# A change to a kernel

A Trainium2 kernel in Tile. Each change is traced through the code before it is run; then its result is given, and at the end why.

## The inputs

From the reference program:

~~~python
D_MODEL = 1024
BATCH = 1
SEQ = 2048
DEPTH = 1
MEM_LEN = 256
RMS_EPS = 1e-6
RW_HEADS = 8
RW_HEAD_DIM = 64
RW_WIDTH = RW_HEADS * RW_HEAD_DIM
DECAY_LORA = 64
AAA_LORA = 64
LNX_EPS = 64e-5
L2_EPS = 1e-12
SW_HEADS = 8
SW_KV_HEADS = 2
SW_GROUP = SW_HEADS // SW_KV_HEADS
SW_HEAD_DIM = 64
SW_WIDTH = SW_HEADS * SW_HEAD_DIM
SW_KV_WIDTH = SW_KV_HEADS * SW_HEAD_DIM
WINDOW = 128
BLOCK = 128
ROPE_THETA = 10000.0
NEG_INF = -1e30
X_HEADS = 4
X_HEAD_DIM = 128
X_WIDTH = X_HEADS * X_HEAD_DIM
N_BRANCHES = 3
IN_SPLITS = (RW_WIDTH, RW_WIDTH, RW_WIDTH, DECAY_LORA, AAA_LORA, RW_WIDTH,
             SW_WIDTH, SW_KV_WIDTH, SW_KV_WIDTH, SW_WIDTH,
             X_WIDTH, X_WIDTH,
             N_BRANCHES * D_MODEL)
IN_WIDTH = sum(IN_SPLITS)
kernel_name = 'hybrid_rwkv7_swa_sink_memxattn_gated'
~~~

The reference program's inputs, by name, type and shape:

~~~text
x: float32 [1, 2048, 1024]
mem: float32 [1, 256, 1024]
positions: int32 [1, 2048]
norm_g: float32 [1, 1024]
mem_norm_g: float32 [1, 1024]
w_in: float32 [1, 1024, 7552]
mu_rkv: float32 [1, 3, 512]
mu_wa: float32 [1, 2, 64]
w0: float32 [1, 512]
w2: float32 [1, 64, 512]
a0: float32 [1, 512]
a2: float32 [1, 64, 512]
k_k: float32 [1, 512]
k_a: float32 [1, 512]
r_k: float32 [1, 8, 64]
lnx_g: float32 [1, 512]
lnx_b: float32 [1, 512]
q_norm_g: float32 [1, 64]
k_norm_g: float32 [1, 64]
sinks: float32 [1, 8]
xq_norm_g: float32 [1, 128]
xk_norm_g: float32 [1, 128]
w_mem_kv: float32 [1, 1024, 1024]
w_proj_a: float32 [1, 512, 1024]
w_proj_b: float32 [1, 512, 1024]
w_proj_c: float32 [1, 512, 1024]
w_out: float32 [1, 1024, 1024]
~~~

## The kernel

This version passes the check below. Parts that the changes do not touch are left out, as marked.

~~~python
import math
from contextlib import ExitStack
import numpy as np
import concourse.bass as bass
import concourse.tile as tile
from concourse import mybir
F32 = mybir.dt.float32
F32R = mybir.dt.float32r
BF16 = mybir.dt.bfloat16
I32 = mybir.dt.int32
AF = mybir.ActivationFunctionType
ALU = mybir.AluOpType
AX = mybir.AxisListType
PSUM = bass.MemoryType.PSUM
T, D, M = 2048, 1024, 256
TB = 512
NG = 12
NRT = 6
PASSES = 4
RING = 10
C = 64
NC_ = TB // C
EPS = 1e-6
DEC = 0.5 * math.exp(-0.5)
B_R, B_K, B_V, B_WA, B_ZA, B_Q, B_SK, B_SV, B_ZB, B_XQ, B_ZC, B_G = 0, 4, 8, 12, 13, 17, 21, 22, 23, 27, 31, 35
PV = {}
# ... lines 27 to 32 left out
NPV = _n
LAT = {"PE": 200, "DVE": 45, "ACT": 35, "POOL": 80, "SP": 30}
NAMES = {mybir.EngineType.PE: "PE", mybir.EngineType.DVE: "DVE", mybir.EngineType.Activation: "ACT",
         mybir.EngineType.Pool: "POOL", mybir.EngineType.SP: "SP"}
class Step:
    def __init__(self, ins, masks):
        self.ins, self.eng = ins, NAMES[ins.engine]
        self.reads, self.writes = ([self.region(a.bass_ap, masks) for a in aps if getattr(a, "bass_ap", None) is not None]
                                   for aps in (ins.ins, ins.outs))
        self.reads, self.writes = ([r for r in l if r] for l in (self.reads, self.writes))
        self.before, self.after, self.opens, self.end, self.held = set(), [], [], None, set()
        self.bytes = 512 * self.n((self.writes + self.reads)[0]) if self.is_dma() else 0
        getattr(self, "cost_" + ("SP" if self.bytes else self.eng))()
    def is_dma(self):
        return isinstance(self.ins, mybir.InstDMA)
    @staticmethod
    def region(ap, masks):
        t, dims = ap.tensor, tuple(tuple(d) for d in ap.ap)
        if not hasattr(t, "source_name"):
            return None
        if t._space != bass.MemoryType.SB:
            return t.name, 1, 1, dims, t._space == PSUM, ap.dtype
        row = math.prod(list(t.shape)[1:])
        key = dims, ap.offset, row
        if key not in masks:
            p, f = divmod(ap.offset, row)
            m = 1 << f
# ... lines 60 to 62 left out
            masks[key] = sum(1 << q for q in range(p // 32, (p + dims[0][1] - 1) // 32 + 1)), m
        return (t.name, *masks[key], dims, False, ap.dtype)
    def n(self, r):
        return math.prod(d[1] for d in r[3][1:])
# ... lines 67 to 80 left out
    def cost_ACT(self):
        r = self.reads[0]
        self.dur = (170 if r[4] else 206) + 0.83 * self.n(r) + 90 * max(0, len(self.reads) - 1)
        if self.ins.func == AF.Sin:
            self.dur += 1300
        self.busy = self.dur - 85
    def cost_DVE(self):
        r, two = self.reads[0] if self.reads else self.writes[0], sum(self.n(x) > 1 for x in self.reads) > 1
        slow = two or r[4] or type(self.ins).__name__ not in ("InstTensorScalarPtr", "InstTensorCopy", "InstMemset")
        self.dur = 155 + (1.05 if slow else 0.53) * self.n(r) + 30 * (len(self.reads) - 1)
        if getattr(self.ins, "is_tensor_tensor_scan", False):
            self.dur = 150 + 2.1 * self.n(r)
        self.busy = max(60, self.dur - 85)
    def cost_POOL(self):
        n = self.n(self.writes[0])
        two = len(self.reads) > 1
        self.dur = (1300 if n > 256 else 900 if n > 64 else 450 + 150 * n) if two else 180 + 0.8 * n
        self.busy = self.dur + 80
    def cost_SP(self):
        self.dur, self.busy = 2200, 420
def steps(instructions, manual, ahead=1000):
# ... lines 102 to 129 left out
    def __init__(self, bufs):
        self.free, self.queue = [None] * bufs, []
# ... lines 132 to 149 left out
    orders = {e: [] for e in clock}
    missing = {s: len(s.before) for s in todo}
    def seen_by(s, b):
        if b.eng == s.eng:
            return 0 if s.eng == "PE" else b.end + 30
        return b.end + LAT[s.eng]
    def room(s):
        at, s.held = 0.0, set()
        for name in s.opens:
            t = tags[source[name]]
            if t.queue[heads[source[name]]] != name or not t.free:
                return None
            old = t.free[0]
            if old:
                at = max([at] + [seen_by(s, b) for b in last[old].values()])
                s.held = s.held | set(last[old].values())
        return at
    def offer(s):
        at = room(s)
        if at is None:
            parked.add(s)
            ready[s.eng].pop(s, None)
        else:
            parked.discard(s)
            ready[s.eng][s] = max([at] + [seen_by(s, b) for b in s.before])
# ... lines 175 to 179 left out
    for _ in todo:
# ... lines 181 to 186 left out
        at, e = best
# ... lines 188 to 249 left out
def order(tc, manual):
    todo = steps(list(tc.nc.cur_bb.bb.instructions), manual)
    tries = []
    for _ in range(PASSES):
        orders = lay_out(tc, todo)
        tries.append((max(s.end for l in orders.values() for s in l), len(tries), orders))
# ... lines 256 to 258 left out
    orders = min(tries, key=lambda t: t[:2])[2]
    how = mybir.DependencyInfo(mybir.DependencyClass.NoSync, mybir.DependencyReason.DATA)
    for l in orders.values():
        for a, b in zip(l, l[1:]):
            tc.add_manual_dep(b.ins, a.ins.name, how, reason="order")
def build(tc, A, nsb=4):
    nc = tc.nc
    es = ExitStack()
    V, S, G, PE = nc.vector, nc.scalar, nc.gpsimd, nc.tensor
    def pool(name, bufs, **kw):
        return es.enter_context(tc.tile_pool(name=name, bufs=bufs, **kw))
    fp = pool("fp", 1)
    hp = pool("hp", 1)
    wp = pool("wp", RING)
    rp = pool("rp", 1)
# ... lines 274 to 277 left out
    cp = pool("cp", 1)
    xp = pool("xp", 1)
    def g2(dt=F32, shape=(128, TB)):
        return gp_.tile(list(shape), dt, name="g2")
    ps = pool("ps", 1, space=PSUM)
    def mm_ps():
        return ps.tile([128, 512], F32, name="mm", bufs=2)
    def rw_ps():
        return ps.tile([128, 512], F32, name="rw", bufs=2)
    def s_ps():
        return ps.tile([128, 512], F32, name="as_", bufs=2)
    def o_ps():
        return ps.tile([128, 512], F32, name="oo", bufs=1)
    manual = {}
    def behind(later, earlier, done=False):
        manual.setdefault(later.ins.name, []).append(earlier.ins.name)
        tc.add_manual_dep(later.ins, earlier.ins.name, mybir.DependencyInfo(
            mybir.DependencyClass.Sync if done else mybir.DependencyClass.NoSync, mybir.DependencyReason.DATA), reason="order")
    def const(name, shape, src=None):
        t = (bp if name == "ident" else fp if name == "eye32" else cp).tile(shape, F32, name="c_" + name)
        nc.sync.dma_start(t, A[name] if src is None else src)
        return t
# ... lines 300 to 304 left out
    ident = const("ident", [128, 128])
    pv = const("pv", [128, NPV])
    x0 = []
    for h in (0, 2):
        x0.append([])
        for i in (h, h + 1):
            x0[-1].append([])
            for u in range(2):
                xt = g2() if h else rp.tile([128, TB], F32, name="rt", bufs=NRT)
# ... lines 314 to 319 left out
    gmask = cp.tile([128, 128], BF16, name="gmask")
    amask = bp.tile([128, 256], BF16, name="amask")
    def pcol(name, i=0):
        o, w = PV[name]
        return pv[:, o + i:o + i + 1]
    def pcols(name):
        o, w = PV[name]
        return pv[:, o:o + w]
    dv = fp.tile([128, 64], F32, name="dv")
    DV = {}
    def derive(name, w):
        o = sum(x[1] for x in DV.values())
        DV[name] = (o, w)
        return dv[:, o:o + w]
    def dcol(name, i=0):
        return dv[:, DV[name][0] + i:DV[name][0] + i + 1]
    for nm in ("mu_r", "mu_k", "mu_v", "mu_wa"):
# ... lines 337 to 342 left out
    smask = bp.tile([128, TB], BF16, name="smask")
    G.memset(smask, 1.0)
    G.memset(smask.rearrange("p (c t) -> p c t", t=C)[:, :, 0], 0.0)
    mhalf = cp.tile([128, 32], F32, name="mhalf")
    G.memset(mhalf, -0.5)
    def rpow(out, in_, add, scale=1.0):
        if scale == 1.0:
            G.tensor_scalar(out, in_, add, None, op0=ALU.add)
        else:
            G.tensor_scalar(out, in_, scale, add, op0=ALU.mult, op1=ALU.add)
        n = out.shape[-1]
        G.tensor_tensor(out, out, mhalf[:, :n], op=ALU.pow)
    dp = pool("dp", 1, space=bass.MemoryType.DRAM)
    kept = {}
    def wblock(src, key=None):
        w = wp.tile([128, 2, 512], F32R, name="whl")
# ... lines 359 to 361 left out
        raw = wp.tile([128, 512], F32, name="whl")
# ... lines 363 to 365 left out
        if key is not None and nsb > 1:
            kept[key] = dp.tile([128, 2, 512], F32, name=f"k{len(kept)}")
            nc.sync.dma_start(kept[key], w.bitcast(F32))
        return w[:, 0], w[:, 1]
    def wtiles(src, k, key=None):
        for b in range(2):
            hi, lo = (t.rearrange("p (k c) -> p k c", k=k // 2) for t in wblock(src[:, b * 512:(b + 1) * 512], key and key + (b,)))
            for j in range(k // 2):
                yield hi[:, j], lo[:, j]
    def gemm3(out, pairs):
        n = len(pairs)
        for i, ((lh, ll), (rh, rl)) in enumerate(pairs):
            PE.matmul(out, lh, rh, start=i == 0, stop=False)
            PE.matmul(out, lh, rl, start=False, stop=False)
            PE.matmul(out, ll, rh, start=False, stop=i == n - 1)
    def norm_T(src_rows, ntile, g, hi, lo, ahead=None):
        ss = xp.tile([128, 4, 2], F32, name="ss", bufs=2)
        rs = xp.tile([128, 4], F32, name="rs", bufs=2)
        def load(h):
            xs = []
            for i in (h, h + 1):
                xs.append([tmp(), tmp()])
                for u in range(2):
                    nc.scalar.dma_start(xs[-1][u], src_rows(i)[:, u * 512:(u + 1) * 512])
            return xs
        for h in range(0, ntile, 2):
            xs = ahead[h // 2] if ahead else load(h)
            for i, xt in zip((h, h + 1), xs):
                for u in range(2):
                    sq = rp.tile([128, 512], BF16, name="ibc", bufs=2)
# ... lines 396 to 414 left out
    def proj(blk, hT, n=TB):
        o = mm_ps()
        gemm3(o[:, :n], [(w, (hT[0][:, k, :n], hT[1][:, k, :n])) for k, w in enumerate(wtiles(A["w_in"][blk], 8, ("in", blk)))])
        return o
    def tok_stat(sq, nh, ntile, out):
        rhs = bones if nh == 2 else ones1
        for i in range(ntile):
            PE.matmul(out[:, i * nh:(i + 1) * nh], sq[:, i * 128:(i + 1) * 128], rhs, start=True, stop=True)
    bones2 = cp.tile([128, 128], F32R, name="bones2")
    V.tensor_copy(bones2.rearrange("p (a b) -> p a b", b=64), bones.unsqueeze(2).to_broadcast([128, 2, 64]))
    ones1 = cp.tile([128, 1], F32, name="ones1")
    V.memset(ones1, 1.0)
    def bcast_T(out, st, nh, ntile):
        w = 128 // nh
        rep = tmp()[:, :ntile * 128]
        V.tensor_copy(rep.rearrange("p (a b) -> p a b", b=w), st[:, :ntile * nh].unsqueeze(2).to_broadcast([128, ntile * nh, w]))
        for i in range(ntile):
            PE.transpose(out[:, i * 128:(i + 1) * 128], rep[:, i * 128:(i + 1) * 128], ident)
    cosT = bp.tile([128, TB], F32, name="cosT")
    sinT = bp.tile([128, TB], F32, name="sinT")
    def rope_tables(b):
        TWO_PI = 2 * math.pi
        parts, rest = [], TWO_PI
        for _ in range(3):
# ... lines 439 to 467 left out
    HALVES = [(i + 16) % 32 for i in range(32)]
    def rope(out, u):
        sh = g2()
        V.stream_shuffle(sh, u, HALVES)
        V.tensor_tensor(u, u, cosT, op=ALU.mult)
        V.tensor_tensor(sh, sh, sinT, op=ALU.mult)
        V.tensor_tensor(out, u, sh, op=ALU.add)
    Kd = [dp.tile([128, 2, M], F32, name=f"mk{h}") for h in range(4)]
    Vd = dp.tile([128, 2, 512], F32, name="mv")
    def hT_tiles():
        return (hp.tile([128, 8, TB], F32R, name="hH"), hp.tile([128, 8, TB], F32R, name="hL"))
    def mem_norm():
        m4 = [[mp.tile([128, 2, M], F32R, name="mB") for _ in range(4)] for _ in range(2)]
        norm_T(None, 2, pcols("mem_norm_g"), *m4, ahead=[mem0])
        return [[t[k // 2][:, k % 2] for k in range(8)] for t in m4]
    LRd = dp.tile([128, 4, 512], F32, name="lr")
    def low_rank():
        for i, h, l in ((0, EV, OD), (1, OD, EV)):
            raw, hi, lo = g2(), g2(F32R), g2(F32R)
            nc.sync.dma_start(raw, A["w2a2"][i])
            S.activation(hi, raw, AF.Copy)
            G.memset(lo[l].bitcast(F32), 0.0)
            V.tensor_tensor(lo[h], raw[h], hi[h].bitcast(F32), op=ALU.subtract)
            for u, t in ((0, hi), (1, lo)):
                nc.sync.dma_start(LRd[:, 2 * i + u], t.bitcast(F32))
    def low_split(t):
        out = []
        for h, l in ((EV, OD), (OD, EV)):
            x = rp.tile([128, TB], F32R, name="lr%d" % len(out))
            S.activation(x[h], t[h], AF.Copy)
            V.tensor_tensor(x[l], t[h], x[h].bitcast(F32), op=ALU.subtract)
            out.append(x)
        return out
    def mem_kv(mT):
        kgs, sts = {}, {}
        def keys(h):
            o = mm_ps()[:, :M]
            gemm3(o, [(w, (mT[0][k], mT[1][k])) for k, w in enumerate(wtiles(A["w_mk"][h], 8))])
            sq = g2()[:, :M]
            S.activation(sq, o, AF.Square)
            kg = g2()[:, :M]
            S.activation(kg, o, AF.Copy, scale=dcol("xg"))
            kgs[h] = sq, kg
        def stats(h):
            st = s_ps()
            tok_stat(kgs[h][0], 1, 2, st)
            rs = xp.tile([128, 8], F32, name="st8", bufs=2)
            V.tensor_copy(rs[:, :2], st[:, :2])
            rpow(rs[:, :2], rs[:, :2], EPS, 1.0 / 128)
            sts[h] = rs
        def scaled(h):
            kg = kgs[h][1]
            bc = s_ps()
            bcast_T(bc, sts[h], 1, 2)
            V.tensor_tensor(kg, kg, bc[:, :M], op=ALU.mult)
            km = rp.tile([128, 2, M], F32R, name="km", bufs=2)
            S.activation(km[:, 0], kg, AF.Copy)
            V.tensor_tensor(km[:, 1], kg, km[:, 0].bitcast(F32), op=ALU.subtract)
            nc.sync.dma_start(Kd[h], km.bitcast(F32))
        o = [o_ps(), s_ps()]
        for h in range(6):
# ... lines 529 to 538 left out
            for k in range(4 * h - 16, 4 * h - 12):
                wh, wl = wblock(A["w_mv"][k])
                for i in range(2):
                    sl = slice(i * 128, (i + 1) * 128)
                    PE.matmul(o[i], mT[0][k][:, sl], wh, start=k == 0, stop=False)
                    PE.matmul(o[i], mT[0][k][:, sl], wl, start=False, stop=False)
                    PE.matmul(o[i], mT[1][k][:, sl], wh, start=False, stop=k == 7)
        for i in range(2):
            t = g2()
            S.activation(t, o[i], AF.Copy)
            nc.sync.dma_start(Vd[:, i], t)
        yield 9.836
    carry = [cp.tile([128, 13], F32, name=f"carry{i}") for i in range(2)]
    G.memset(carry[0], 0.0)
    Sst = bp.tile([128, 4, 64], F32, name="Sst")
    G.memset(Sst, 0.0)
    Pt = cp.tile([128, NC_, 65], F32, name="Pt")
    G.memset(Pt, 1.0)
    def chunks(t):
        return t.rearrange("p (c t) -> p c t", t=C)
    def shift(o, blk, mu, omu, sb, tag, bufs=1):
        t = rp.tile([128, TB], F32, name=tag, bufs=bufs)
        S.activation(t, o, AF.Copy, scale=omu)
        V.scalar_tensor_tensor(t[:, 1:], o[:, :TB - 1], mu, t[:, 1:], op0=ALU.mult, op1=ALU.add)
        V.scalar_tensor_tensor(t[:, 0:1], carry[sb % 2][:, blk:blk + 1], mu, t[:, 0:1], op0=ALU.mult, op1=ALU.add)
        V.tensor_copy(carry[1 - sb % 2][:, blk:blk + 1], o[:, TB - 1:TB])
        return t
    def tmp(tag="rt", bufs=NRT):
        return rp.tile([128, TB], F32, name=tag, bufs=bufs)
    EV, OD = slice(0, 64), slice(64, 128)
    pend = []
    def rwkv_prep(p, i, Z, sb, hT, lwla, group):
        def big(name):
            if not i:
                return rp.tile([128, NC_, 128], F32, name=name)
            t = wp.tile([128, NC_, 128], F32, name="whl")
            G.memset(t[:, 0, 0:1], 0.0)
            return t
        QE, QO, AB, BK = (big(n) for n in ("QE", "QO", "AB", "BK"))
        bk = BK.rearrange("p c (s t) -> p c s t", t=C)
        kp = proj(B_K + p, hT)
        k = shift(kp, B_K + p, pcol("mu_k", p), dcol("omu_k", p), sb, "rk_")
        w4 = xp.tile([128, 4, 128], F32R, name="w4", bufs=2)
        nc.sync.dma_start(w4.bitcast(F32), LRd[:, :, p * 128:(p + 1) * 128])
        pw, pa = rw_ps(), rw_ps()
        for d, o in enumerate((pw, pa)):
            for u in range(2):
                PE.matmul(o, w4[:, 2 * d + u], lwla[d], start=u == 0, stop=u == 1)
        th = tmp()
        S.activation(th, pw, AF.Tanh, scale=0.5, bias=dcol("hw0", p))
        ta = tmp()
        S.activation(ta, pa, AF.Tanh, scale=0.5, bias=dcol("ha0", p))
        V.tensor_scalar(th, th, 1.0, None, op0=ALU.add)
        cum = tmp()
        V.tensor_tensor_scan(cum, smask, th, 0.0, ALU.mult, ALU.add)
        S.activation(Pt[:, :, 1:], chunks(cum), AF.Exp, scale=-DEC)
        Pl = xp.tile([128, NC_], F32, name="Pl", bufs=4)
        S.activation(Pl, Pt[:, :, C], AF.Copy)
        iP = tmp()
        S.activation(iP, cum, AF.Exp, scale=DEC)
        while pend:
            pend.pop(0)()
        yield 10.317
        sq = tmp()
        S.activation(sq, k, AF.Square, scale=pcol("k_k", p))
        st = rw_ps()
        tok_stat(sq, 2, 4, st)
        rs = xp.tile([128, 8], F32, name="st8", bufs=2)
        V.tensor_scalar(rs, st[:, :8], 1e-24, None, op0=ALU.max)
        V.reciprocal(rs, rs)
        rs2 = rw_ps()
        bcast_T(rs2, rs, 2, 4)
        kkh = tmp()
        V.tensor_scalar(kkh, k, dcol("hk_k", p), None, op0=ALU.mult)
        t1 = tmp()
        V.tensor_tensor(chunks(t1), chunks(kkh), Pt[:, :, :C], op=ALU.mult)
        for Q, h in ((QE, EV), (QO, OD)):
            V.scalar_tensor_tensor(Q[h, :, :C], chunks(t1)[h], -2.0, chunks(rs2)[h], op0=ALU.mult, op1=ALU.mult)
        t2 = tmp()
        V.scalar_tensor_tensor(t2, ta, 1.0, kkh, op0=ALU.add, op1=ALU.mult)
        for s, h in ((0, EV), (1, OD)):
            V.tensor_tensor(bk[h, :, s], chunks(t2)[h], chunks(iP)[h], op=ALU.mult)
        f = tmp()
        S.activation(f, ta, AF.Identity, scale=dcol("hk_a", p), bias=dcol("ohk_a", p))
        V.tensor_tensor(k, k, f, op=ALU.mult)
        for s, h in ((1, EV), (0, OD)):
            V.tensor_tensor(bk[h, :, s], chunks(k)[h], chunks(iP)[h], op=ALU.mult)
        rpj = proj(B_R + p, hT)
        r = shift(rpj, B_R + p, pcol("mu_r", p), dcol("omu_r", p), sb, "rr_")
        for Q, h in ((QE, EV), (QO, OD)):
            V.tensor_tensor(Q[h, :, C:], chunks(r)[h], Pt[h, :, 1:], op=ALU.mult)
        V.scalar_tensor_tensor(r, r, dcol("hr_k", p), k, op0=ALU.mult, op1=ALU.mult)
        rkh, rkl = (rp.tile([128, TB], F32R, name="rt", bufs=NRT) for _ in range(2))
        S.activation(rkh, r, AF.Copy)
        V.tensor_tensor(rkl, r, rkh.bitcast(F32), op=ALU.subtract)
        yield 12
        pb = rw_ps()
        PE.matmul(pb, bones2, rkh, start=True, stop=False)
        PE.matmul(pb, bones2, rkl, start=False, stop=True)
        yt = yp.tile([128, TB], F32, name="ya")
        S.activation(yt, pb, AF.Copy)
        for c0 in range(0, NC_, 4):
            two = ((QE, EV, OD), (QO, OD, EV))
            gs = [rw_ps().rearrange("p (c t) -> p c t", c=4) for _ in two]
            for c in range(4):
                for (Q, h, oh), g in zip(two, gs):
                    PE.matmul(g[:, c], BK[h, c0 + c], Q[h, c0 + c], start=True, stop=True)
            for (Q, h, oh), g in zip(two, gs):
                V.tensor_tensor(AB[h, c0:c0 + 4], g[h], gmask[h].unsqueeze(1).to_broadcast([64, 4, 128]), op=ALU.mult)
                V.tensor_tensor(Q[oh, c0:c0 + 4], g[oh], gmask[oh].unsqueeze(1).to_broadcast([64, 4, 128]), op=ALU.mult)
        Nc = rp.tile([128, NC_, 32], F32, name="Nc")
        for q in range(4):
            qs = slice(32 * q, 32 * q + 32)
            S.activation(Nc[qs], AB[qs, :, 32 * (q % 2):32 * (q % 2) + 32], AF.Copy)
        yield 6.862
        Y = rp.tile([128, NC_, 32], F32, name="Yi")
        V.tensor_copy(Y, eye32.unsqueeze(1).to_broadcast([128, NC_, 32]))
        for s in range(31):
            n = 31 - s
            bc = rp.tile([128, NC_, 32], F32, name="ibc", bufs=2)
            V.stream_shuffle(bc[:, :, :n], Nc[:, :, s + 1:], [s] * 32)
            V.tensor_tensor(bc[:, :, :n], bc[:, :, :n], Y[:, :, s:s + 1].to_broadcast([128, NC_, n]), op=ALU.mult)
            V.tensor_tensor(Y[:, :, s + 1:], Y[:, :, s + 1:], bc[:, :, :n], op=ALU.add)
        yield 18.909
        X = rp.tile([128, NC_, 32], F32, name="ibc", bufs=2)
        V.transpose(X.rearrange("p a b -> p (a b)"), Y.rearrange("p a b -> p (a b)"))
        for q in range(4):
            qs = slice(32 * q, 32 * q + 32)
            S.activation(AB[qs, :, 32 * (q % 2):32 * (q % 2) + 32], Y[qs], AF.Copy)
        vp = proj(B_V + p, hT)
        v = shift(vp, B_V + p, pcol("mu_v", p), dcol("omu_v", p), sb, "rk_")
        pks = [rw_ps().rearrange("p (c t) -> p c t", c=4) for _ in range(2)]
        for c in range(NC_):
            PE.transpose(pks[c // 4][:, c % 4], BK[:, c], ident)
        for k in range(2):
            S.activation(BK[:, 4 * k:4 * k + 4], pks[k], AF.Copy)
        R = rp.tile([128, NC_, 32], F32, name="ibc", bufs=2)
        pr = rw_ps().rearrange("p (c t) -> p c t", t=32)
        po = pr[:, NC_:]
        halves = [(slice(b, b + 32), slice(b + 32, b + 64)) for b in (0, 64)]
        for c in range(NC_):
            for u, l in halves:
                PE.matmul(pr[l, c], AB[u, c, 32:64], X[u, c], start=True, stop=True)
        for u, l in halves:
            V.tensor_copy(R[l], pr[l, :NC_])
        V.tensor_tensor(yt, yt, v, op=ALU.mult)
        pv_ = rw_ps().rearrange("p (c e v) -> p c e v", c=NC_ // 2, e=2)
        for c in range(NC_ // 2):
            PE.transpose(pv_[:, c].rearrange("p e v -> p (e v)"), v[:, 2 * c * C:2 * (c + 1) * C], ident)
        Zc = Z[:, i].rearrange("p e (c o) v -> p e c o v", o=2)
        for o, h in enumerate((EV, OD)):
            S.activation(Zc[OD, 0, :, o], pv_[h, :, 0], AF.Copy)
            S.activation(Zc[EV, 1, :, o], pv_[h, :, 1], AF.Copy)
        for c in range(NC_):
            for u, l in halves:
                PE.matmul(po[u, c], R[l, c], Y[l, c], start=True, stop=True)
        for u, l in halves:
            S.activation(AB[u, :, 32:64], po[u, :NC_], AF.Copy)
        yield 2.967
        for e, h in ((0, EV), (1, OD)):
            S.activation(Z[h, i, e, 0], Sst[h, p], AF.Copy)
        group.append((p, (QE, QO), AB, BK, Pl, yt))
    def rwkv_chain(group, Z, hT, yas):
        n = len(group)
        per = NC_ // n
        HH = [(i, e, h, g) for i, g in enumerate(group) for e, h in ((0, EV), (1, OD))]
        ycs = []
        def burst(ms, prev=None, after=()):
            for m in ms:
                for u in after:
                    behind(m, u, True)
                if prev:
                    behind(m, prev)
                after, prev = (), m
            return prev
        def yslot(i, c, e):
            return yps[OD if (c + e) % 2 else EV, i, c % per // 2, e]
        def from_u(c):
            return [PE.matmul(yslot(i, c, e), g[2][h, c, C:], Z[h, i, e, c], start=False, stop=i == n - 1 and c % per == per - 1) for i, e, h, g in HH]
        upds = []
        for c in range(NC_):
            if c % per == 0:
                yps = ps.tile([128, n, per // 2, 2, C], F32, name="yps", bufs=1)
            pw = rw_ps()[:, :n * C].rearrange("p (i t) -> p i t", i=n)
            prev = burst([PE.matmul(pw[h, i], g[1][e][:, c, :C], Z[:, i, e, c], start=True, stop=True) for i, e, h, g in HH], None, upds)
            burst([PE.matmul(yslot(i, c, e), g[1][e][:, c, C:], Z[:, i, e, c], start=i == 0 and c % per == 0, stop=False) for i, e, h, g in HH], prev)
            W = rp.tile([128, n, C], F32, name="W", bufs=1)
            V.tensor_copy(W, pw)
            SP = rp.tile([128, n, C], F32, name="SP", bufs=1)
            for i, e, h, g in HH:
                S.activation(SP[h, i], Z[h, i, e, c], AF.Copy, scale=g[4][h, c:c + 1])
            pu = rw_ps()[:, :n * C].rearrange("p (i t) -> p i t", i=n)
            prev = burst([PE.matmul(pu[h, i], g[2][h, c, :C], W[h, i], start=True, stop=True) for i, e, h, g in HH])
            if c % per:
                prev = burst(from_u(c - 1), prev)
            V.tensor_copy(Z[EV, :n, 0, c], pu[EV])
            upd = V.tensor_copy(Z[OD, :n, 1, c], pu[OD])
            pS = rw_ps()[:, :n * 2 * C].rearrange("p (i e t) -> p i e t", i=n, e=2)
            prev = burst([PE.matmul(pS[:, i], g[3][:, c], Z[:, i, :, c], start=True, stop=True) for i, g in enumerate(group)], prev, [upd])
            upds = [V.scalar_tensor_tensor(Sst[h, g[0]] if c == NC_ - 1 else Z[h, i, e, c + 1], pS[h, i, e], g[4][h, c:c + 1], SP[h, i], op0=ALU.mult, op1=ALU.add)
                    for i, e, h, g in HH]
            yield 4.247
            if c % per == per - 1:
                burst(from_u(c), prev, upds[:1])
                mean = xp.tile([128, 8], F32, name="st8", bufs=2)
                V.tensor_reduce(mean, yps.rearrange("p i t e v -> p (i t e) v"), axis=AX.X, op=ALU.add)
                V.tensor_scalar(mean, mean, 1.0 / C, None, op0=ALU.mult)
                for i in range(n):
                    if c < per:
                        ycs.append(tmp())
                    V.tensor_tensor(chunks(ycs[i])[:, c // per * per:(c // per + 1) * per], yps[:, i].rearrange("p t e v -> p (t e) v"),
                                    mean[:, i * per:(i + 1) * per].unsqueeze(2).to_broadcast([128, per, C]), op=ALU.subtract)
        for (p, _, _, _, _, yt), yc in zip(group, ycs):
            ysq = tmp()
            S.activation(ysq, yc, AF.Square)
            var = xp.tile([128, 8], F32, name="var", bufs=2)
            V.tensor_reduce(var, chunks(ysq), axis=AX.X, op=ALU.add)
            rpow(var, var, 64e-5, 1.0 / C)
            z = silu2(B_ZA + p, hT)
            def rest(p=p, yt=yt, yc=yc, var=var, z=z):
                V.tensor_tensor(chunks(yc), chunks(yc), var.unsqueeze(2).to_broadcast([128, NC_, C]), op=ALU.mult)
                pt = rw_ps()
                for i in range(4):
                    PE.transpose(pt[:, i * 128:(i + 1) * 128], yc[:, i * 128:(i + 1) * 128], ident)
                yn = tmp()
                S.activation(yn[EV], pt[EV], AF.Identity, scale=dcol("hlnx_g", p)[EV], bias=dcol("hlnx_b", p)[EV])
                yo, po_ = (t.rearrange("p (i a t) -> p i a t", a=2, t=C) for t in (yn[OD], pt[OD]))
                for a in range(2):
                    S.activation(yo[:, :, a], po_[:, :, 1 - a], AF.Identity, scale=dcol("hlnx_g", p)[OD], bias=dcol("hlnx_b", p)[OD])
                V.tensor_tensor(yt, yt, yn, op=ALU.add)
                V.tensor_tensor(yt, yt, z, op=ALU.mult)
                yas.append(yt)
            pend.append(rest)
        yield 10.587
    def silu2(blk, hT):
        o = proj(blk, hT)
        t = g2()
        S.activation(t, o, AF.Tanh, scale=0.5)
        V.scalar_tensor_tensor(t, t, 1.0, o, op0=ALU.add, op1=ALU.mult)
        return t
    def split_y(y, yh, yl, br, j, sb):
        a = yp.tile([128, TB], F32R, name="yh")
        b = yp.tile([128, TB], F32R, name="yl")
        S.activation(a, y, AF.Copy)
        V.tensor_tensor(b, y, a.bitcast(F32), op=ALU.subtract)
        yh.append(a)
        yl.append(b)
    def cross_head(h, sb, hT, yh, yl):
        km = rp.tile([128, 2, M], F32R, name="km", bufs=2)
        nc.sync.dma_start(km.bitcast(F32), Kd[h])
        vm = rp.tile([128, 2, 128], F32, name="vm", bufs=2)
        nc.sync.dma_start(vm, Vd[:, :, h * 128:(h + 1) * 128])
        o = proj(B_XQ + h, hT)
        qh, ql = g2(F32R), g2(F32R)
        S.activation(qh, o, AF.Copy)
        V.tensor_tensor(ql, o, qh.bitcast(F32), op=ALU.subtract)
        sq = g2()
        S.activation(sq, o, AF.Square)
        yield 1.717
        st = s_ps()
        tok_stat(sq, 1, 4, st)
        rs = xp.tile([128, 8], F32, name="st8", bufs=2)
        V.tensor_copy(rs[:, :4], st[:, :4])
        rpow(rs[:, :4], rs[:, :4], 128 * EPS)
        mx = xp.tile([128, 8], F32, name="mx", bufs=2)
        sps = []
        for t2 in range(2):
            sp = s_ps().rearrange("p (a m) -> p a m", a=2)
            for i in range(2):
                tk = slice((2 * t2 + i) * 128, (2 * t2 + i + 1) * 128)
                gemm3(sp[:, i], [((qh[:, tk], ql[:, tk]), (km[:, 0], km[:, 1]))])
            V.tensor_reduce(mx[:, 2 * t2:2 * t2 + 2], sp, axis=AX.X, op=ALU.max)
            sps.append(sp)
        V.scalar_tensor_tensor(mx[:, :4], mx[:, :4], -1.0, rs[:, :4], op0=ALU.mult, op1=ALU.mult)
        prs = []
        for t2 in range(2):
            pr = g2(shape=(128, 2, M))
            for i in range(2):
                q = 2 * t2 + i
                S.activation(pr[:, i], sps[t2][:, i], AF.Exp, scale=rs[:, q:q + 1], bias=mx[:, q:q + 1],
                             accum_out=mx[:, 4 + q:5 + q])
            prs.append(pr)
        dn = xp.tile([128, 8], F32, name="dn", bufs=2)
        V.tensor_scalar(dn[:, :4], mx[:, 4:], 2.0, None, op0=ALU.mult)
        V.reciprocal(dn[:, :4], dn[:, :4])
        yield 5.667
        oo = o_ps()
        for t2 in range(2):
            pt = s_ps().rearrange("p (k i t) -> p k i t", k=2, i=2)
            for i in range(2):
                q = 2 * t2 + i
                V.tensor_scalar(prs[t2][:, i], prs[t2][:, i], dn[:, q:q + 1], None, op0=ALU.mult)
                for kt in range(2):
                    PE.transpose(pt[:, kt, i], prs[t2][:, i, kt * 128:(kt + 1) * 128], ident)
            pts = g2(shape=(128, 2, 256))
            S.activation(pts.rearrange("p k t -> p (k t)"), pt.rearrange("p k i t -> p (k i t)"), AF.Copy)
            for kt in range(2):
                PE.matmul(oo[:, t2 * 256:(t2 + 1) * 256], vm[:, kt], pts[:, kt], start=kt == 0, stop=kt == 1)
        yield 3
        z = silu2(B_ZC + h, hT)
        V.tensor_tensor(z, oo, z, op=ALU.mult)
        split_y(z, yh, yl, "c", h, sb)
        yield 6.427
    kH = bp.tile([128, 2, 128 + TB], F32R, name="KsH")
    kL = bp.tile([128, 2, 128 + TB], F32R, name="KsL")
    vt = bp.tile([128, 5, 128], F32, name="Vt")
    def swa_kv(sb, hT):
# ... lines 846 to 854 left out
        S.activation(kg, kp, AF.Copy, scale=pcol("k_g"))
        st = s_ps()
        tok_stat(sq, 2, 4, st)
        rs = xp.tile([128, 8], F32, name="st8", bufs=2)
# ... lines 859 to 863 left out
        V.tensor_tensor(kg, kg, bc, op=ALU.mult)
# ... lines 865 to 873 left out
        pt = s_ps()
# ... lines 875 to 877 left out
    def swa_pair(j, sb, hT, yh, yl):
# ... lines 879 to 883 left out
        S.activation(qg, qp, AF.Copy, scale=pcol("q_g"))
# ... lines 885 to 892 left out
        rs = xp.tile([128, 8], F32, name="st8", bufs=2)
# ... lines 894 to 896 left out
        mx = xp.tile([128, 4, 4], F32, name="mxs", bufs=2)
# ... lines 898 to 916 left out
        dn = xp.tile([128, 4, 2], F32, name="dns", bufs=2)
# ... lines 918 to 925 left out
        V.tensor_scalar(dn, dn, 2.0, None, op0=ALU.mult)
# ... lines 927 to 929 left out
        for b in range(4):
# ... lines 931 to 938 left out
            P_ = g2(shape=(128, 2, 2, 128))
            S.activation(P_[:, :, kb0:], pt[:, :, kb0:], AF.Copy)
            for kb in range(kb0, 2):
                for i, h in enumerate((EV, OD)):
                    PE.matmul(ops_[h, b * 128:(b + 1) * 128], vt[:, b + kb, g * 64:(g + 1) * 64], P_[:, i, kb], start=kb == kb0, stop=kb == 1)
        yield 4
        z = silu2(B_ZB + j, hT)
        V.tensor_tensor(z, ops_, z, op=ALU.mult)
        split_y(z, yh, yl, "b", j, sb)
        yield 6
    def gate(i, o, hT):
        gp = proj(B_G + 8 * i + o, hT)
        t = g2()
        S.activation(t, gp, AF.Tanh, scale=0.5)
        return t
    def merge(i, yh, yl, accs, hT, first=False, orange=range(8), gates=None):
        for o in orange:
# ... lines 956 to 960 left out
            if first:
                acc = mp.tile([128, TB], F32, name="mB")
# ... lines 963 to 967 left out
    def output(sb, accs):
        mh, ml = [], []
        for o in range(8):
            a = g2(F32R)
            S.activation(a, accs[o], AF.Copy)
            b = mp.tile([128, TB], F32R, name="mB")
            V.tensor_tensor(b, accs[o], a.bitcast(F32), op=ALU.subtract)
            mh.append(a)
            ml.append(b)
        for n in range(2):
            op = [mm_ps(), s_ps(), mm_ps(), s_ps()]
            last = n == 1 and sb == nsb - 1
            ws = [wblock(A["w_out"][n, k], ("out", n, k)) for k in range(8)] if last else None
            def add(k, tt, wh, wl):
                tk = slice(tt * 128, (tt + 1) * 128)
                PE.matmul(op[tt], mh[k][:, tk], wh, start=k == 0, stop=False)
                PE.matmul(op[tt], mh[k][:, tk], wl, start=False, stop=False)
                PE.matmul(op[tt], ml[k][:, tk], wh, start=False, stop=k == 7)
            for k in range(0 if last else 8):
                w = wblock(A["w_out"][n, k], ("out", n, k))
# ... lines 988 to 997 left out
    def masks():
        for t, n in ((gmask, "gmask"), (amask, "amask")):
            full = g2()[:, :t.shape[1]]
            nc.sync.dma_start(full, A[n])
            G.tensor_copy(t, full)
    def x_norm(sb):
        t = hT_tiles()
        norm_T(lambda i: A["x"][sb * TB + i * 128:sb * TB + (i + 1) * 128, :], 4, pcols("norm_g"), *t, ahead=None if sb else x0)
        return t
    mT = mem_norm()
    hT = x_norm(0)
    low_rank()
    masks()
    for _ in mem_kv(mT):
        pass
    for sb in range(nsb):
        wa = proj(B_WA, hT)
        lwla = shift(wa, B_WA, pcol("mu_wa"), dcol("omu_wa"), sb, "rt", NRT)
        S.activation(lwla[EV], lwla[EV], AF.Tanh)
        lwla = low_split(lwla)
        yas = []
        ya, yb, yc_ = ([], []), ([], []), ([], [])
        accs = []
        def stream_r():
            n = 2 if sb else 1
            for p0 in range(0, 4, n):
                group, Z = [], rp.tile([128, 2, 2, NC_, C], F32, name="Z")
                for p in range(p0, p0 + n):
                    yield from rwkv_prep(p, p - p0, Z, sb, hT, lwla, group)
                yield from rwkv_chain(group, Z, hT, yas)
            while pend:
                pend.pop(0)()
            yield 0.412
        def stream_f():
            for h in range(4):
                yield from cross_head(h, sb, hT, *yc_)
            rope_tables(sb)
            yield from swa_kv(sb, hT)
            yield 6.938
            for j in range(4):
                yield from weave(swa_pair(j, sb, hT, *yb), merge(2, *yc_, accs, hT, first=True, orange=(2 * j, 2 * j + 1)))
            yield from merge(1, *yb, accs, hT)
            for o in range(8):
                gates.append(gate(0, o, hT))
                yield 5.908
        gates = []
        def slower(g, f):
            for d in g:
                yield f * d
        for _ in weave(stream_r(), slower(stream_f(), 1.531)):
            pass
        for p in range(4):
            split_y(yas[p], *ya, "a", p, sb)
        for _ in merge(0, *ya, accs, hT, gates=gates):
            pass
# ... lines 1053 to 1057 left out
def weave(*gens):
    live = [[0.0, i, g] for i, g in enumerate(gens)]
    now = 0.0
    while live:
        live.sort(key=lambda x: x[:2])
        e = live[0]
        try:
            d = next(e[2])
        except StopIteration:
            live.pop(0)
            continue
        e[0] += d
# ... lines 1070 to 1073 left out
def perm64():
    return np.concatenate([np.r_[0:16], np.r_[32:48], np.r_[16:32], np.r_[48:64]])
def host(inputs):
    f = np.float32
    g = {k: np.asarray(v)[0] if k not in ("x", "mem", "positions") else np.asarray(v) for k, v in inputs.items()}
    pm = perm64()
    w = g["w_in"]
# ... lines 1081 to 1084 left out
    A = {}
# ... lines 1086 to 1093 left out
    pvs = {"norm_g": g["norm_g"], "mem_norm_g": g["mem_norm_g"], "mu_r": g["mu_rkv"][0], "mu_k": g["mu_rkv"][1],
           "mu_v": g["mu_rkv"][2], "mu_wa": g["mu_wa"].reshape(-1), "w0": g["w0"], "a0": g["a0"], "k_k": g["k_k"],
           "k_a": g["k_a"], "r_k": g["r_k"].reshape(-1), "lnx_g": g["lnx_g"], "lnx_b": g["lnx_b"],
           "q_g": np.tile(g["q_norm_g"][pm], 2), "k_g": np.tile(g["k_norm_g"][pm], 2),
           "xq_g": g["xq_norm_g"], "xk_g": g["xk_norm_g"]}
    A["pv"] = np.concatenate([pvs[n].reshape(PV[n][1], 128).T for n in PV], axis=1)
    A["sinks"] = np.broadcast_to(g["sinks"][None, :], (128, 8))
    A["w2a2"] = np.stack([np.concatenate([g[n], g[n]], axis=0) for n in ("w2", "a2")])
    A["ident"] = np.eye(128, dtype=f)
    pI, cI = np.arange(128)[:, None], np.arange(128)[None, :]
    A["gmask"] = np.where(cI < 64, pI % 64 < cI, pI % 64 <= cI - 64).astype(f)
# ... lines 1105 to 1109 left out
    inv = INV[ch % 32]
    A["ropec"] = np.stack([inv, np.where(ch < 32, -1.0, 1.0).astype(f)], axis=1)
    return {k: np.ascontiguousarray(v) for k, v in A.items()}
INV = (10000.0 ** (-np.arange(32) / 32)).astype(np.float32)
def kernel(**inputs):
# ... lines 1115 to 1118 left out
    for n, a in host(inputs).items():
        arrays["in_" + n] = a
        A[n] = nc.dram_tensor("in_" + n, a.shape, mybir.dt.from_np(a.dtype), kind="ExternalInput").ap()
    A["out"] = nc.dram_tensor("out_0", (T, D), F32, kind="ExternalOutput").ap()
# ... lines 1123 to 1127 left out
~~~

## The check

Each version is built for the chip and then run in the instruction-level simulator with its race detector on. The run must end, and the outputs must be finite and agree with the reference within bounds. A version can fail by a data race, a semaphore race, a deadlock, NaN or inf, wrong values, a read of memory that it has not written, or a refusal by the build. The simulator fills memory that was never written with NaN and refuses most reads of bytes that still belong to an earlier tile. Tile gives a tile its slot at its first write; tiles of one tag take their slots in the order in which the code first writes them, while other ready work may be reordered; a deadlock over slots is found when the kernel is built.

## Change 1, to the kernel above

~~~diff
--- before.py
+++ after.py
@@ -16,8 +16,8 @@
 TB = 512
 NG = 12
 NRT = 6
-PASSES = 4
-RING = 10
+PASSES = 3
+RING = 9
 C = 64
 NC_ = TB // C
 EPS = 1e-6
@@ -566,15 +566,11 @@
     def tmp(tag="rt", bufs=NRT):
         return rp.tile([128, TB], F32, name=tag, bufs=bufs)
     EV, OD = slice(0, 64), slice(64, 128)
-    pend = []
-    def rwkv_prep(p, i, Z, sb, hT, lwla, group):
-        def big(name):
-            if not i:
-                return rp.tile([128, NC_, 128], F32, name=name)
-            t = wp.tile([128, NC_, 128], F32, name="whl")
-            G.memset(t[:, 0, 0:1], 0.0)
-            return t
-        QE, QO, AB, BK = (big(n) for n in ("QE", "QO", "AB", "BK"))
+    FT = rp.tile([128, NC_, 4, 128], F32, name="FT")
+    Vs = rp.tile([128, 4, NC_, C], F32, name="Vs")
+    Pl = cp.tile([128, 2, 4, NC_], F32, name="Pl")
+    def rwkv_prep(p, sb, hT, lwla, group):
+        QE, QO, BK, AB = (FT[:, :, u] for u in range(4))
         bk = BK.rearrange("p c (s t) -> p c s t", t=C)
         kp = proj(B_K + p, hT)
         k = shift(kp, B_K + p, pcol("mu_k", p), dcol("omu_k", p), sb, "rk_")
@@ -592,12 +588,9 @@
         cum = tmp()
         V.tensor_tensor_scan(cum, smask, th, 0.0, ALU.mult, ALU.add)
         S.activation(Pt[:, :, 1:], chunks(cum), AF.Exp, scale=-DEC)
-        Pl = xp.tile([128, NC_], F32, name="Pl", bufs=4)
-        S.activation(Pl, Pt[:, :, C], AF.Copy)
+        S.activation(Pl[:, sb % 2, p], Pt[:, :, C], AF.Copy)
         iP = tmp()
         S.activation(iP, cum, AF.Exp, scale=DEC)
-        while pend:
-            pend.pop(0)()
         yield 10.317
         sq = tmp()
         S.activation(sq, k, AF.Square, scale=pcol("k_k", p))
@@ -646,6 +639,7 @@
             for (Q, h, oh), g in zip(two, gs):
                 V.tensor_tensor(AB[h, c0:c0 + 4], g[h], gmask[h].unsqueeze(1).to_broadcast([64, 4, 128]), op=ALU.mult)
                 V.tensor_tensor(Q[oh, c0:c0 + 4], g[oh], gmask[oh].unsqueeze(1).to_broadcast([64, 4, 128]), op=ALU.mult)
+        G.tensor_tensor(BK, BK, Pl[:, sb % 2, p].unsqueeze(2).to_broadcast([128, NC_, 128]), op=ALU.mult)
         Nc = rp.tile([128, NC_, 32], F32, name="Nc")
         for q in range(4):
             qs = slice(32 * q, 32 * q + 32)
@@ -685,91 +679,106 @@
         pv_ = rw_ps().rearrange("p (c e v) -> p c e v", c=NC_ // 2, e=2)
         for c in range(NC_ // 2):
             PE.transpose(pv_[:, c].rearrange("p e v -> p (e v)"), v[:, 2 * c * C:2 * (c + 1) * C], ident)
-        Zc = Z[:, i].rearrange("p e (c o) v -> p e c o v", o=2)
+        Vc = Vs[:, p].rearrange("p (c o) v -> p c o v", o=2)
         for o, h in enumerate((EV, OD)):
-            S.activation(Zc[OD, 0, :, o], pv_[h, :, 0], AF.Copy)
-            S.activation(Zc[EV, 1, :, o], pv_[h, :, 1], AF.Copy)
+            S.activation(Vc[OD, :, o], pv_[h, :, 0], AF.Copy)
+            S.activation(Vc[EV, :, o], pv_[h, :, 1], AF.Copy)
         for c in range(NC_):
             for u, l in halves:
                 PE.matmul(po[u, c], R[l, c], Y[l, c], start=True, stop=True)
         for u, l in halves:
             S.activation(AB[u, :, 32:64], po[u, :NC_], AF.Copy)
+        D = [dp.tile([128, NC_, w, 128], F32, name=f"f{sb}{p}{w}") for w in (3, 1)]
+        nc.sync.dma_start(D[0], FT[:, :, :3])
+        nc.sync.dma_start(D[1], FT[:, :, 3:])
         yield 2.967
-        for e, h in ((0, EV), (1, OD)):
-            S.activation(Z[h, i, e, 0], Sst[h, p], AF.Copy)
-        group.append((p, (QE, QO), AB, BK, Pl, yt))
-    def rwkv_chain(group, Z, hT, yas):
+        group.append((p, D, yt))
+    def burst(ms, prev=None, after=()):
+        for m in ms:
+            for u in after:
+                behind(m, u, True)
+            if prev:
+                behind(m, prev)
+            after, prev = (), m
+        return prev
+    def rwkv_chain(group, sb, hT, yas):
         n = len(group)
-        per = NC_ // n
-        HH = [(i, e, h, g) for i, g in enumerate(group) for e, h in ((0, EV), (1, OD))]
-        ycs = []
-        def burst(ms, prev=None, after=()):
-            for m in ms:
-                for u in after:
-                    behind(m, u, True)
-                if prev:
-                    behind(m, prev)
-                after, prev = (), m
-            return prev
+        HH = [(i, e, h) for i in range(n) for e, h in ((0, EV), (1, OD))]
+        ycs = [tmp() for _ in range(n)]
+        def states():
+            Z = rp.tile([128, n, 2, C], F32, name="Z", bufs=2)
+            return Z, ((Z[EV, :, 0], EV), (Z[OD, :, 1], OD))
         def yslot(i, c, e):
-            return yps[OD if (c + e) % 2 else EV, i, c % per // 2, e]
-        def from_u(c):
-            return [PE.matmul(yslot(i, c, e), g[2][h, c, C:], Z[h, i, e, c], start=False, stop=i == n - 1 and c % per == per - 1) for i, e, h, g in HH]
-        upds = []
+            return yps[OD if e else EV, i, c % 2]
+        def from_u(c, Z, g):
+            return [PE.matmul(yslot(i, c, e), g(i, 3)[h, C:], Z[h, i, e], start=False, stop=i == n - 1 and c % 2 == 1) for i, e, h in HH]
+        def factors(c):
+            Fs = []
+            for j in range(0, n, 2):
+                Fs.append(wp.tile([128, 2, 4, 128], F32, name="whl"))
+                for u in range(2):
+                    nc.sync.dma_start(Fs[-1][:, u, :3], group[j + u][1][0][:, c])
+                    nc.sync.dma_start(Fs[-1][:, u, 3:], group[j + u][1][1][:, c])
+            return lambda i, u: Fs[i // 2][:, i % 2, u]
+        Z, halves = states()
+        for z, h in halves:
+            S.activation(z, Sst[h], AF.Copy)
+        upds, old = [], None
         for c in range(NC_):
-            if c % per == 0:
-                yps = ps.tile([128, n, per // 2, 2, C], F32, name="yps", bufs=1)
+            g = factors(c)
+            G.tensor_copy(Z[OD, :, 0], Vs[OD, :, c])
+            G.tensor_copy(Z[EV, :, 1], Vs[EV, :, c])
+            if c % 2 == 0:
+                yps = ps.tile([128, n, 2, C], F32, name="yps", bufs=1)
             pw = rw_ps()[:, :n * C].rearrange("p (i t) -> p i t", i=n)
-            prev = burst([PE.matmul(pw[h, i], g[1][e][:, c, :C], Z[:, i, e, c], start=True, stop=True) for i, e, h, g in HH], None, upds)
-            burst([PE.matmul(yslot(i, c, e), g[1][e][:, c, C:], Z[:, i, e, c], start=i == 0 and c % per == 0, stop=False) for i, e, h, g in HH], prev)
+            prev = burst([PE.matmul(pw[h, i], g(i, e)[:, :C], Z[:, i, e], start=True, stop=True) for i, e, h in HH], None, upds)
+            burst([PE.matmul(yslot(i, c, e), g(i, e)[:, C:], Z[:, i, e], start=i == 0 and c % 2 == 0, stop=False) for i, e, h in HH], prev)
             W = rp.tile([128, n, C], F32, name="W", bufs=1)
             V.tensor_copy(W, pw)
             SP = rp.tile([128, n, C], F32, name="SP", bufs=1)
-            for i, e, h, g in HH:
-                S.activation(SP[h, i], Z[h, i, e, c], AF.Copy, scale=g[4][h, c:c + 1])
+            for z, h in halves:
+                G.tensor_tensor(SP[h], z, Pl[h, sb % 2, :, c:c + 1].to_broadcast([64, n, C]), op=ALU.mult)
             pu = rw_ps()[:, :n * C].rearrange("p (i t) -> p i t", i=n)
-            prev = burst([PE.matmul(pu[h, i], g[2][h, c, :C], W[h, i], start=True, stop=True) for i, e, h, g in HH])
-            if c % per:
-                prev = burst(from_u(c - 1), prev)
-            V.tensor_copy(Z[EV, :n, 0, c], pu[EV])
-            upd = V.tensor_copy(Z[OD, :n, 1, c], pu[OD])
-            pS = rw_ps()[:, :n * 2 * C].rearrange("p (i e t) -> p i e t", i=n, e=2)
-            prev = burst([PE.matmul(pS[:, i], g[3][:, c], Z[:, i, :, c], start=True, stop=True) for i, g in enumerate(group)], prev, [upd])
-            upds = [V.scalar_tensor_tensor(Sst[h, g[0]] if c == NC_ - 1 else Z[h, i, e, c + 1], pS[h, i, e], g[4][h, c:c + 1], SP[h, i], op0=ALU.mult, op1=ALU.add)
-                    for i, e, h, g in HH]
-            yield 4.247
-            if c % per == per - 1:
-                burst(from_u(c), prev, upds[:1])
-                mean = xp.tile([128, 8], F32, name="st8", bufs=2)
-                V.tensor_reduce(mean, yps.rearrange("p i t e v -> p (i t e) v"), axis=AX.X, op=ALU.add)
-                V.tensor_scalar(mean, mean, 1.0 / C, None, op0=ALU.mult)
+            prev = burst([PE.matmul(pu[h, i], g(i, 3)[h, :C], W[h, i], start=True, stop=True) for i, e, h in HH])
+            if c % 2:
+                prev = burst(from_u(c - 1, *old), prev)
+            upds = [V.tensor_copy(z, pu[h]) for z, h in halves]
+            pS = rw_ps()[:, :n * C].rearrange("p (i t) -> p i t", i=n)
+            prev = burst([PE.matmul(pS[h, i], g(i, 2)[:, e * C:(e + 1) * C], Z[:, i, e], start=True, stop=True) for i, e, h in HH], prev, upds[1:])
+            if c % 2:
+                burst(from_u(c, Z, g), prev)
+            old = Z, g
+            if c < NC_ - 1:
+                Z, halves = states()
+            upds = [V.tensor_tensor(z if c < NC_ - 1 else Sst[h], pS[h], SP[h], op=ALU.add) for z, h in halves]
+            yield 5.5
+            if c % 2:
                 for i in range(n):
-                    if c < per:
-                        ycs.append(tmp())
-                    V.tensor_tensor(chunks(ycs[i])[:, c // per * per:(c // per + 1) * per], yps[:, i].rearrange("p t e v -> p (t e) v"),
-                                    mean[:, i * per:(i + 1) * per].unsqueeze(2).to_broadcast([128, per, C]), op=ALU.subtract)
-        for (p, _, _, _, _, yt), yc in zip(group, ycs):
+                    S.activation(chunks(ycs[i])[:, c - 1:c + 1], yps[:, i], AF.Copy)
+        for (p, _, yt), yc in zip(group, ycs):
+            mean = xp.tile([128, 8], F32, name="st8", bufs=2)
+            V.tensor_reduce(mean, chunks(yc), axis=AX.X, op=ALU.add)
+            V.tensor_scalar(mean, mean, 1.0 / C, None, op0=ALU.mult)
+            V.tensor_tensor(chunks(yc), chunks(yc), mean.unsqueeze(2).to_broadcast([128, NC_, C]), op=ALU.subtract)
             ysq = tmp()
             S.activation(ysq, yc, AF.Square)
             var = xp.tile([128, 8], F32, name="var", bufs=2)
             V.tensor_reduce(var, chunks(ysq), axis=AX.X, op=ALU.add)
             rpow(var, var, 64e-5, 1.0 / C)
             z = silu2(B_ZA + p, hT)
-            def rest(p=p, yt=yt, yc=yc, var=var, z=z):
-                V.tensor_tensor(chunks(yc), chunks(yc), var.unsqueeze(2).to_broadcast([128, NC_, C]), op=ALU.mult)
-                pt = rw_ps()
-                for i in range(4):
-                    PE.transpose(pt[:, i * 128:(i + 1) * 128], yc[:, i * 128:(i + 1) * 128], ident)
-                yn = tmp()
-                S.activation(yn[EV], pt[EV], AF.Identity, scale=dcol("hlnx_g", p)[EV], bias=dcol("hlnx_b", p)[EV])
-                yo, po_ = (t.rearrange("p (i a t) -> p i a t", a=2, t=C) for t in (yn[OD], pt[OD]))
-                for a in range(2):
-                    S.activation(yo[:, :, a], po_[:, :, 1 - a], AF.Identity, scale=dcol("hlnx_g", p)[OD], bias=dcol("hlnx_b", p)[OD])
-                V.tensor_tensor(yt, yt, yn, op=ALU.add)
-                V.tensor_tensor(yt, yt, z, op=ALU.mult)
-                yas.append(yt)
-            pend.append(rest)
-        yield 10.587
+            V.tensor_tensor(chunks(yc), chunks(yc), var.unsqueeze(2).to_broadcast([128, NC_, C]), op=ALU.mult)
+            pt = rw_ps()
+            for i in range(4):
+                PE.transpose(pt[:, i * 128:(i + 1) * 128], yc[:, i * 128:(i + 1) * 128], ident)
+            yn = tmp()
+            y4, p4 = (t.rearrange("p (i a t) -> p i a t", a=2, t=C) for t in (yn, pt))
+            for e, h in ((0, EV), (1, OD)):
+                for a, from_ in ((0, EV), (1, OD)):
+                    S.activation(y4[h, :, a], p4[from_, :, e], AF.Identity, scale=dcol("hlnx_g", p)[h], bias=dcol("hlnx_b", p)[h])
+            V.tensor_tensor(yt, yt, yn, op=ALU.add)
+            V.tensor_tensor(yt, yt, z, op=ALU.mult)
+            yas.append(yt)
+            yield 5.3
     def silu2(blk, hT):
         o = proj(blk, hT)
         t = g2()
@@ -1019,15 +1028,10 @@
         ya, yb, yc_ = ([], []), ([], []), ([], [])
         accs = []
         def stream_r():
-            n = 2 if sb else 1
-            for p0 in range(0, 4, n):
-                group, Z = [], rp.tile([128, 2, 2, NC_, C], F32, name="Z")
-                for p in range(p0, p0 + n):
-                    yield from rwkv_prep(p, p - p0, Z, sb, hT, lwla, group)
-                yield from rwkv_chain(group, Z, hT, yas)
-            while pend:
-                pend.pop(0)()
-            yield 0.412
+            group = []
+            for p in range(4):
+                yield from rwkv_prep(p, sb, hT, lwla, group)
+            yield from rwkv_chain(group, sb, hT, yas)
         def stream_f():
             for h in range(4):
                 yield from cross_head(h, sb, hT, *yc_)
~~~

### Trace

1. The diff, hunk by hunk.
 - `PASSES` 4→3 and `RING` 10→9: scheduling tries and slots of tag "whl".
 - `FT`, `Vs`, `Pl` become long-lived tiles. QE, QO, BK, AB become `FT[:, :, u]`.
 - `Pl[:, sb % 2, p]` takes the chunk decay; the `pend` drain goes.
 - A new `G.tensor_tensor(BK, BK, Pl...)`.
 - V goes to `Vs[:, p]`. Factors go to DRAM tiles `D[0]`, `D[1]`.
 - `rwkv_chain` runs all four pairs at once: `Fs` in "whl", `Z` with 2 slots, one-bank `yps`, `ycs` of four "rt" tiles.
 - The tail (mean, norm, transpose back) is rewritten without `rest`.
 - `stream_r` runs four preps and one chain.

2. Space. Per partition, FT is 8·4·128·4 = 16384 B, the same as the four old 4096 B tiles. Vs is 8192. Z is 2·2048 = 4096 against 8192 before. W and SP grow from 512 to 1024 each. Pl is 256 against 4·32 = 128. The ring gives back 4096. The net is 8192−4096+1024+128−4096 = +1152 B. The total cannot be formed, because pool lines are left out, and the growth is small.

3. Is every byte of FT written before the DMAs read it? QE: `Q[h, :, :C]` and `Q[h, :, C:]` fill EV, and `Q[oh, c0:c0 + 4]` fills OD with 128 columns for c0 = 0 and 4. QO mirrors it. AB is filled by `AB[h, c0:c0 + 4]`, once for each half. BK is filled by `bk[h, :, s]` for s = 0, 1 on each half. So `FT[:, :, :3]` and `FT[:, :, 3:]` are complete. For p+1 the writes to FT overlap the DMA reads of the same tile, and Tile orders those from its access history.

4. The decay fold. Formerly the update was pS·Pl + Z·Pl. Now BK is scaled by `Pl[...].unsqueeze(2)` while its partition is still the channel, before `PE.transpose(pks...)`. The g matmuls that need unscaled BK come earlier in code, and the in-place write is a WAR against them. Pl for this p was written before the first yield. After transposition the columns are channels, already scaled, and the new update is `pS[h] + SP[h]`. The algebra agrees. Both GpSimd inputs are in SBUF, as the engine requires.

5. The state product. The transposed BK has rows (s, t). For EV channels s=0 is b and s=1 is k; for OD channels s=1 is b. With e=0, Z holds u in EV and v in OD; with e=1, u in OD and v in EV. `g(i, 2)[:, e * C:(e + 1) * C]` picks the 64 channels of head e and writes `pS[h, i]`. Rows pair b with u and k with v in both cases. pS is 4·64 = 256 columns, half a bank.

6. V. `Vc[OD, :, o]` takes `pv_[h, :, 0]` and `Vc[EV, :, o]` takes `pv_[h, :, 1]`, with o the parity of the chunk: the old Zc placement. `Vs[OD, :, c]` is [64,4,64], matching `Z[OD, :, 0]`. All p are written before the chain starts.

7. The DRAM round trip. D[0] is [128,8,3,128] and `[:, c]` is [128,3,128], which goes into `Fs[-1][:, u, :3]`; D[1] goes into `3:`. The order is QE, QO, BK, AB, and `g(i, e)`, `g(i, 2)`, `g(i, 3)` use it so. j = 0, 2 gives two tiles, and `Fs[i // 2][:, i % 2, u]` reaches all four. Names such as f002, f001, f012 are unique. The Trainium skill's DMA page says that a DMA reading what an earlier one wrote needs the earlier one's completion semaphore. These are pool tiles, whose RAW dependencies Tile turns into waits.

8. Z slots. c=0: Z0 comes from Sst, and Z1 is first written by the final add. c=1: `from_u(0, *old)` reads Z0, then from_u(1) reads Z1, then Z2 takes Z0's slot. c=2: Z3 takes Z1's slot, whose last readers ran in c=1. c=7: no new Z, and `Sst[h]` is written. Is the old state lost before SP? `SP[h]` reads z in code before `V.tensor_copy(z, pu[h])`, so that is a tracked WAR. SP is complete, because EV and OD are both written.

9. The whl ring at 9. In the chain the old and the current factors hold four tiles, and no wblock opens in code order while all four are held. Does `ws` in the last `output` overrun? Eight w are held, and since their blocks were put in `kept` at sb=0 the eighth needs no raw: eight, within nine. Once the old helpers `big` are gone nothing else holds the ring. In code order the count never passes 9, so opening in code order closes no cycle. The body of `wblock` is partly left out.

10. The "rt" slots at 6. Four ycs are first written at c=1 and live until their transposes. In the tail at p=0: four yc plus ysq = 5; ysq ends at the reduce and this yc at its transposes, so yn makes 4. `lwla` was replaced by lr0 and lr1 before the streams. Hidden lines of swa_pair and swa_kv may use more and cannot be counted.

11. PSUM. yps is 4·2·64·4 = 2048 B, one bank; mm 2, rw 2, as_ 2, oo 1, yps 1 make 8. Rw order is pw, pu, pS: pS needs pw's slot, free after `V.tensor_copy(W, pw)`. The tag's serial lifetimes fit two slots.

12. Flags in yps. At c=0, i=0 the start matmul for e=0 clears the EV quadrants and the one for e=1 clears OD; the burst chains them ahead of i=1..3. At c=1 column slot 1 is still clear, so start=False overwrites, and from_u(0) and from_u(1) add. The Trainium skill's PSUM page makes bits per quadrant and column, and here EV/OD fall in different quadrants. Could y(1) pass y(0)? `region` gives a PSUM tile one mask, so both touch the same region; the dependency code itself in `steps` is left out. The ACT evacuations at odd c read completed slots, and the next yps waits for them.

13. Manual edges. pw(c) waits on upds of c−1, pS on the OD copy of u, and from_u(c) follows pS. All point backward in code, so there is no cycle. The old from_u `upds[:1]` wait goes with its deferred position; its operands' data dependencies remain.

14. The tail. yc partitions are (e, t) and its columns (chunk, v). A transposed 128-block i has partitions (chunk parity, v) and columns (e, t). The wanted yn is (e, v) by (i, a, t). `y4[h, :, a]` from `p4[from_, :, e]` is that mapping for all four (e, a). Is an ACT input at partition 0 with scale and bias at partition 64 legal? The input is in PSUM and the scalars follow the output half. The Trainium skill does not state a ban for ScalarE; its refusal by start partition covers named VectorE ops with SBUF inputs. The case stays a small risk. Mean and variance reduce over v per chunk, giving [128,8].

15. Live yt. Four "ya" tiles stay alive until `split_y`, as they did before through `yas`. `gates` hold eight "g2" plus one z: under 12. `pend` has no remaining printed use.

16. Weighing. No printed line gives a certain fault. The riskiest new access is the DRAM reload of factors into the shrunken ring, closed by Tile's tracking of `D` and by the count in step 9. Left open are the uncounted "rt" users, the 1152 B and the mixed-partition ACT operands. A pass is forecast.

Verdict before the run: it passes the check (chance of passing: 77 in 100).

### Result

The version passed the check.

## Why change 1 passed

A near version failed with a data race:

~~~text
PsumBankConflict: PSUM bank conflict (core 0): PE WRITE(yps_3942) and the earlier PE WRITE(yps_3942) both use PSUM bank 7, partitions 64-95, and nothing orders them: the earlier instruction is PE instruction #1724 and engine PE is only synchronized with PE instructions through #1716. PSUM collision: two Tensor Engine matmuls from different row tiles (stationary operands at SBUF partitions 64 and 0, tiling mode 64x64) write the same PSUM bank quadrant (partitions 64-127 and 64-127) without ordering. The PE array runs different row tiles of one tiling mode concurrently; on trn2 this is NRT error 1004 (PSUM_COLLISION) at 4 or more fp32 columns per matmul and silently wrong sums at 1-2 columns.
[cut]
~~~

From that version to this one:

~~~diff
--- before.py
+++ after.py
@@ -710,5 +710,5 @@
             return Z, ((Z[EV, :, 0], EV), (Z[OD, :, 1], OD))
         def yslot(i, c, e):
-            return yps[OD if (c + e) % 2 else EV, i, e]
+            return yps[OD if e else EV, i, c % 2]
         def from_u(c, Z, g):
             return [PE.matmul(yslot(i, c, e), g(i, 3)[h, C:], Z[h, i, e], start=False, stop=i == n - 1 and c % 2 == 1) for i, e, h in HH]
@@ -772,8 +772,8 @@
                 PE.transpose(pt[:, i * 128:(i + 1) * 128], yc[:, i * 128:(i + 1) * 128], ident)
             yn = tmp()
-            S.activation(yn[EV], pt[EV], AF.Identity, scale=dcol("hlnx_g", p)[EV], bias=dcol("hlnx_b", p)[EV])
-            yo, po_ = (t.rearrange("p (i a t) -> p i a t", a=2, t=C) for t in (yn[OD], pt[OD]))
-            for a in range(2):
-                S.activation(yo[:, :, a], po_[:, :, 1 - a], AF.Identity, scale=dcol("hlnx_g", p)[OD], bias=dcol("hlnx_b", p)[OD])
+            y4, p4 = (t.rearrange("p (i a t) -> p i a t", a=2, t=C) for t in (yn, pt))
+            for e, h in ((0, EV), (1, OD)):
+                for a, from_ in ((0, EV), (1, OD)):
+                    S.activation(y4[h, :, a], p4[from_, :, e], AF.Identity, scale=dcol("hlnx_g", p)[h], bias=dcol("hlnx_b", p)[h])
             V.tensor_tensor(yt, yt, yn, op=ALU.add)
             V.tensor_tensor(yt, yt, z, op=ALU.mult)
~~~

The place most open to breakage is `from_u`, whose matmuls take the 64 rows `h`. At odd `c`, `burst(from_u(c - 1, *old), prev)` and `burst(from_u(c, Z, g), prev)` fill one `yps` bank. Only NoSync queue order links them: the pS wait on `upds[1:]` follows the pu copy, and pu precedes `from_u(c - 1)`.

The line that keeps it right is `return yps[OD if e else EV, i, c % 2]`. In `from_u`, row tile 0 always writes EV and row tile 64 always writes OD.

In the near version, `(c + e) % 2` sent even c, e=1 (rows 64) to OD, and then odd c, e=0 (rows 0) to OD as well. That matches the message's stationary operands at 64 and 0 on partitions 64-127 of bank 7; the exact pair is likely. The rule is in the message and on the Trainium skill's PSUM page: different row tiles of one tiling mode may not write one bank quadrant unordered.

The starting kernel also used the parity slot. There, pw waited on all `upds`, and the last `from_u(c)` waited on `upds[:1]`. Those updates read pS, which was queued after `from_u(c - 1)`. The second hunk restores the layout: `y4[h, :, a]` from `p4[from_, :, e]`.

On a chip. No chip run of this version is shown, and a pass in the simulator leaves that open.

The trace in hindsight. The forecast was right, but no step closed the real risk. Step 12 asked about order inside `yps` and leaned on the left-out code of `steps`; it never compared row tiles. Step 13 saw the `upds[:1]` wait go and checked only operand data, though that wait also separated row tiles.

Step 7 is false in "Names such as f002, f001, f012": `w` is 3 or 1, so the names are f003, f001, f013; they are still unique.

Step 14's mapping holds. The result settles, for the build and simulator, the SBUF growth of step 2, the "rt" count of step 10 and the mixed-partition ACT operands. Steps 9 and 10 rested partly on left-out lines.

To carry over. When a change drops a wait between 64-row matmuls that share a PSUM bank, list the stationary start partition and output quadrant of each, and check that no quadrant gets two row tiles with only queue order between them.
